# A change to a kernel

A Trainium2 kernel in Tile. Each change is traced through the code before it is run; then its result is given, and at the end why.

## The inputs

From the reference program:

~~~python
D_MODEL = 1024
BATCH = 1
SEQ = 256
DEPTH = 2
N_A_LAYERS = DEPTH // 2
N_B_LAYERS = DEPTH - N_A_LAYERS
A_HEADS = 8
A_HEAD_DIM = 128
A_WIDTH = A_HEADS * A_HEAD_DIM
A_CONV = 4
A_CHUNK = 64
B_HEADS = 16
B_GROUPS = 2
B_HPG = B_HEADS // B_GROUPS
B_HEAD_DIM = 64
B_WIDTH = B_HEADS * B_HEAD_DIM
N_BRANCH = 3
L_CMP = 32
CMP_STRIDE = 16
CMP_HIDDEN = 256
L_SLC = 64
N_SEL = 16
WINDOW = 512
Q_BLOCK = 64
NUM_BUCKETS = 32
MAX_DISTANCE = 128
EPS = 1e-6
NEG_INF = -1e30
SEL_BOOST = 1e9
CHUNK = 64
N_MIXERS = 2
N_SB_LAYERS = (DEPTH + 1) // 2
N_RG_LAYERS = DEPTH // 2
SB_HEADS = 16
SB_HEAD_DIM = D_MODEL // SB_HEADS
Q_BLOCK_2 = 128
RG_WIDTH = D_MODEL
RG_BLOCKS = 16
RG_BLOCK_DIM = RG_WIDTH // RG_BLOCKS
RG_CONV = 4
RG_C = 8.0
D_FF = 4 * D_MODEL
_drawn_inputs = setup_inputs
def setup_inputs(seed=0):
    out = dict(first_inputs(seed))
    for name, value in second_inputs(seed + 1).items():
        if name != "x":
            out[name + "_2"] = value
    return out
def setup_inputs(seed=0):
    import zlib
    import numpy as np
    out = dict(_drawn_inputs(seed))
    spreads = {}
    factors = {'rel_bias': 4.528,
     'ada_b': 2.994,
     'norm_g': 6.985,
     'a_onorm_g': 8.0,
     'kv_norm_g': 8.0,
     'cmp_pos_k': 8.0,
     'cmp_pos_v': 8.0,
     'cmp_k_w1': 4.197,
     'cmp_k_w2': 4.169,
     'norm_mix_2': 5.027,
     'norm_mlp_2': 3.659,
     'rg_conv_b_2': 5.342,
     'rg_b_a_2': 64.0,
     'rg_b_x_2': 49.05,
     'norm_final_2': 7.561}
    for name, (base, spread) in spreads.items():
        noise = np.random.default_rng([zlib.crc32(name.encode()), seed]).standard_normal(out[name].shape)
        drawn = base * np.exp(spread * noise) if base else spread * noise
        out[name] = __import__('jax').numpy.asarray(drawn.astype(out[name].dtype))
    for name, factor in factors.items():
        out[name] = (out[name] * factor).astype(out[name].dtype)
    return out
~~~

## The kernel

This version passes the check below. Parts that the changes do not touch are left out, as marked.

~~~python
import math
from contextlib import ExitStack
import numpy as np
import concourse.bass as bass
import concourse.tile as tile
from concourse import mybir
from concourse._compat import with_exitstack
F32 = mybir.dt.float32
F32R = mybir.dt.float32r
AF = mybir.ActivationFunctionType
OP = mybir.AluOpType
PSUM = bass.MemoryType.PSUM
DRAM = bass.MemoryType.DRAM
P = 128
T = 256
NB = 8
D = 1024
BIG = 1e30
EPS = 1e-6
NC = 15
_V = {}
def _vec_layout():
    at = 0
    for name, n in [
        ("ada_b0", 24), ("ada_b1", 24), ("norm_g0", 8), ("norm_g1", 8), ("kv_g", 8), ("final_g", 8),
        ("mix0", 8), ("mix1", 8), ("mlp0", 8), ("mlp1", 8), ("norm_final", 8), ("aconv", 96), ("rconv", 32),
        ("rconv_b", 8), ("rb_a", 8), ("rb_x", 8), ("lam", 8), ("onorm", 1), ("pos_k", 16), ("pos_v", 16),
        ("dt", 1), ("alog", 1),
    ]:
        _V[name] = (at, n)
        at += n
    return at
NV = _vec_layout()
_C = {}
def _const_layout():
    at = 0
    for name, n in [
        ("ident", 128), ("dmask", 128), ("lvl", 512), ("lv0", 32), ("bd32", 128), ("idp", 32), ("sel127", 128),
        ("flip", 128), ("rowmask", 1), ("sbmask", 384), ("lrev", 128),
    ]:
        _C[name] = (at, n)
        at += n
    return at
NCST = _const_layout()
def _consts():
    c = np.zeros((P, NCST), np.float32)
    def put(name, a):
        at, n = _C[name]
        c[:, at:at + n] = np.asarray(a, np.float32).reshape(P, n)
# ... lines 50 to 71 left out
def _bias_consts():
# ... lines 73 to 79 left out
    for k in range(384):
        if d[k] >= 0:
            c[b[k], k] = 1.0
        else:
            c[32:, k] = BIG
    return c
@with_exitstack
def block_kernel(ctx, tc, I, out, stop=None):
    nc = tc.nc
    pe, act, dve, pool, sync = nc.tensor, nc.scalar, nc.vector, nc.gpsimd, nc.sync
    cst = ctx.enter_context(tc.tile_pool(name="cst", bufs=1))
    wp = ctx.enter_context(tc.tile_pool(name="wp", bufs=4))
    xp = ctx.enter_context(tc.tile_pool(name="xp", bufs=2))
    sp = ctx.enter_context(tc.tile_pool(name="sp", bufs=2))
    psm = ctx.enter_context(tc.tile_pool(name="psm", bufs=2, space=PSUM))
    psd = ctx.enter_context(tc.tile_pool(name="psd", bufs=6, space=PSUM))
    dram = ctx.enter_context(tc.tile_pool(name="dram", bufs=1, space=DRAM))
    vec = cst.tile([P, NV], F32, name="vec")
    sync.dma_start(vec, I["vecs"])
    cc = cst.tile([P, NCST - 512], F32, name="cc")
    ones = cst.tile([P, P], F32, name="ones")
    pool.memset(ones, 1.0)
    def V(name, i=None):
        at, n = _V[name]
        return vec[:, at:at + n] if i is None else vec[:, at + i:at + i + 1]
    def C(name, a=0, n=None):
        at, m = _C[name]
        return cc[:, at + a:at + (m if n is None else a + n)]
    ident = C("ident")
    def bank():
        return psd.tile([P, 512], F32, name="bk")
    def load(name, u, p=None):
        raw = p.tile([P, D], F32, name="raw") if p else wp.tile([P, D], F32, name="raw", bufs=6)
        sync.dma_start(raw, I[name][u])
        return raw
    def split_w(raw_u, eng=None, p=wp):
        b = 4
        H = p.tile([P, 1024], F32R, name="wH", bufs=b)
        L = p.tile([P, 1024], F32R, name="wL", bufs=b)
        act.activation(H, raw_u, AF.Copy)
        (eng or dve).tensor_tensor(L, raw_u, H, OP.subtract)
        return H, L
    def units(name, us, on_pool=lambda u: False, ahead=1, raw=(), first=()):
        yield from first[:-ahead]
        q = list(first[-ahead:])
        for i, u in enumerate(us):
            q.append(split_w(raw[i] if i < len(raw) else load(name, u), pool if on_pool(u) else dve))
            if len(q) > ahead:
                yield q.pop(0)
        yield from q
    PE_ORDER = {mybir.EngineType.PE}
    early = []
    def ahead_of(name=None, us=()):
        if name:
            early.append([split_w(load(name, u), pool, wx) for u in us])
    clock = [0.0]
    queue = []
    def start(gen, wait=0.0):
        queue.append([clock[0] + wait, gen])
    def later(wait, cost, fn):
        def gen():
            fn()
            yield cost, None
        start(gen(), wait)
    def spend(cost):
        clock[0] += cost
        while queue:
            e = min(queue, key=lambda e: e[0])
            if e[0] > clock[0]:
                break
            cost, wait = next(e[1], (0.0, None))
            clock[0] += cost
            if wait is None:
                queue.remove(e)
            else:
                e[0] = clock[0] + wait
    def drain():
        while queue:
            spend(0.1)
    def proj(ps, W, X):
        for k in range(NB):
            proj_k(ps, W, X, k)
            spend(0.327)
    def proj_many(pss, Ws, X):
        for k in range(NB):
            for ps, W in zip(pss, Ws):
                proj_k(ps, W, X, k)
    def proj_k(ps, W, X, k, fresh=True, last=True):
        h, l = [w[:, k * P:(k + 1) * P] for w in W]
        xH, xL = X[0][k], X[1][k]
        pe.matmul(ps, h, xH, start=fresh and k == 0, stop=False)
        pe.matmul(ps, h, xL, start=False, stop=False)
        pe.matmul(ps, l, xH, start=False, stop=last and k == NB - 1)
    def split_x(x, k, g=None, tag="x"):
        H = xp.tile([P, T], F32R, name=f"{tag}H{k}")
        L = xp.tile([P, T], F32R, name=f"{tag}L{k}")
        if g is None:
            act.activation(H, x, AF.Copy)
            dve.tensor_tensor(L, x, H, OP.subtract)
        else:
            act.activation(H, x, AF.Copy, scale=g)
            dve.scalar_tensor_tensor(L, x, g, H, OP.mult, OP.subtract)
        return H, L
    def split_all(xs, g=None, tag="x"):
        r = [split_x(x, k, None if g is None else g(k), tag) for k, x in enumerate(xs)]
        return [a for a, _ in r], [b for _, b in r]
    def add_split(X, x, k, g=None):
        for a, b in zip(X, split_x(x, k, g)):
            a.append(b)
    def proj_t(ps, Ws, X, t, nk, n, u0=0, pin=False):
        for u, (H, L) in enumerate(Ws):
            for i in range(nk):
                k = (u0 + u) * nk + i
                h, l = H[:, i * n:(i + 1) * n], L[:, i * n:(i + 1) * n]
                s = slice(t * P, (t + 1) * P)
                first = pe.matmul(ps, X[0][k][:, s], h, start=(k == 0), stop=False)
                if pin and u + i == 0:
                    tc.keep_in_program_order(first)
                pe.matmul(ps, X[1][k][:, s], h, start=False, stop=False)
                pe.matmul(ps, X[0][k][:, s], l, start=False, stop=(k == NB - 1))
    class OutProj:
        def __init__(self, name, n=NB, on_pool=lambda u: False):
            self.u, self.n, self.k = units(name, range(n), on_pool), n, 0
            self.acc = None
        def step(self, y):
            if self.acc is None:
                self.acc = [p.tile([P, 512], F32, name=m).rearrange("p (a t) -> p a t", a=2)
                            for p, m in ((psm, "mm"), (psm, "mm"), (psd, "bk"), (psd, "bk"))]
            H, L = next(self.u)
            yH, yL = y
            end = self.k == self.n - 1
            for n in range(NB):
                o = self.acc[n // 2][:, n % 2, :]
                s = slice(n * P, (n + 1) * P)
                pe.matmul(o, H[:, s], yH, start=self.k == 0 and n % 2 == 0, stop=False)
                pe.matmul(o, H[:, s], yL, start=False, stop=False)
                pe.matmul(o, L[:, s], yH, start=False, stop=end and n % 2 == 1)
                spend(0.327)
            self.k += 1
        def out(self, n):
            return self.acc[n // 2][:, n % 2, :]
    def rsqrt(y, x, tag):
        n = int(np.prod(x.shape[1:]))
        t = sp.tile([P, 2, 16], F32, name=tag + "n")
        hx, t = t[:x.shape[0], 0, :n], t[:x.shape[0], 1, :n]
        if len(x.shape) == 3:
            hx, t = [v.rearrange("p (a b) -> p a b", a=x.shape[1]) for v in (hx, t)]
        i32 = mybir.dt.int32
# ... lines 228 to 230 left out
        for _ in range(3):
            if n <= 2:
# ... lines 233 to 235 left out
                for i in range(n):
                    c = slice(i, i + 1)
                    dve.scalar_tensor_tensor(y[:, c], t[:, c], 1.5, y[:, c], OP.add, OP.mult)
            else:
                dve.tensor_tensor(t, y, y, OP.mult)
                dve.tensor_tensor(t, t, hx, OP.mult)
                dve.scalar_tensor_tensor(y, t, 1.5, y, OP.add, OP.mult)
    def row_of(ps, col):
        return pe.transpose(ps, col.to_broadcast([P, P]), ident)
    class Stats:
        def __init__(self, n=1):
            self.ps = bank()[:, 0:2 * n].rearrange("p (t n) -> p t n", t=2)
            self.acc = []
        def square(self, x, k, g=1.0):
            s = xp.tile([P, T], F32, name=f"h{k}", bufs=1)
            act.activation(s, x, AF.Square, scale=g)
            if k:
                pool.tensor_tensor(self.acc[-1], self.acc[-1], s, OP.add)
            else:
                self.acc.append(s)
        def squares(self, xs, g=None):
            for k, x in enumerate(xs):
                self.square(x, k, g(k) if g else 1.0)
        def add(self, x, k):
            s = xp.tile([P, T], F32, name=f"h{k}", bufs=1)
            act.activation(s, x, AF.Square)
            for t in range(2):
                pe.matmul(self.ps[:, t, :], s[:, t * P:(t + 1) * P], ones[:, 0:1], start=k == 0 and t == 0, stop=k == NB - 1 and t == 1)
        def sums(self):
            for i, sq in enumerate(self.acc):
                for t in range(2):
                    pe.matmul(self.ps[:, t, i:i + 1], sq[:, t * P:(t + 1) * P], ones[:, 0:1], start=True, stop=True)
        def rstd_cols(self, tag):
            ms = sp.tile([P, 2], F32, name="ms")
            dve.tensor_scalar(ms, self.ps[:, :, 0], 1.0 / D, EPS, OP.mult, OP.add)
            rc = sp.tile([P, 2], F32, name=tag + "c")
            rsqrt(rc, ms, "ms")
            return rc
        def rstd(self, tag):
            rc = self.rstd_cols(tag)
            return rows_of(rc, tag), rc
    def rows_of(rc, tag):
        ps = psd.tile([P, T], F32, name="bk")
        for t in range(2):
            tc.keep_in_program_order(row_of(ps[:, t * P:(t + 1) * P], rc[:, t:t + 1]))
        r = sp.tile([P, T], F32, name=tag)
        act.activation(r, ps, AF.Copy)
        return r
    def lockstep(lanes, n=1):
        for _ in range(n):
            for l in list(lanes):
                if next(l, 1) == 1:
                    lanes.remove(l)
    def finish(xs):
        for k in range(NB):
            sync.dma_start(out[:, k, :], xs[k])
    def table(name):
        tc.keep_in_program_order(act.preload_act_table_set(name))
    table("natural_log_exp_and_others")
    crow = wp.tile([P, D], F32, name="raw", bufs=6)
    sync.dma_start(crow, I["c"].partition_broadcast(P))
    sil = cst.tile([P, D], F32, name="sil")
# ... lines 298 to 300 left out
    mods = [cst.tile([P, 24], F32, name=f"mod{l}") for l in range(2)]
    def ada(l, u, p=None):
        raw = load("ada", 24 * l + u, p)
        dve.tensor_tensor_reduce(out=raw, in0=raw, in1=sil, scale=1.0, scalar=V(f"ada_b{l}", u), op0=OP.mult, op1=OP.add,
                                 accum_out=mods[l][:, u:u + 1])
    def scale_(l, k):
        return mods[l][:, 2 * k:2 * k + 1]
    def shift_(l, k):
        return mods[l][:, 2 * k + 1:2 * k + 2]
    def gate_(l, k):
        return mods[l][:, 16 + k:17 + k]
    with ExitStack() as ph:
        ph.enter_context(tc.manual_schedule(engines={mybir.EngineType.PE, mybir.EngineType.SP}))
        dp = ph.enter_context(tc.tile_pool(name="dp", bufs=1))
        gs = dp.tile([P, NB], F32, name="gs")
        gb = dp.tile([P, NB], F32, name="gb")
        wba = dp.tile([P, NB, 64], F32, name="wba")
        with tc.tile_pool(name="ap", bufs=7) as ap:
            sync.dma_start(cc[:, 0:P], I["consts"][:, 0:P])
            x = []
            xa = xp.tile([P, NB, T], F32, name="r", bufs=1)
# ... lines 322 to 326 left out
            X = [], []
            for k in range(NB):
# ... lines 329 to 338 left out
                if k in (1, 2, 3):
                    for i in range(2):
                        u = len(w0)
                        w0.append(split_w(load("a_in", u), pool if i else dve, ap if u > 1 else wp))
                hk = xp.tile([P, T], F32, name=f"h{k}", bufs=1)
                pool.tensor_tensor(hk, x[k], rs, OP.mult)
                dve.scalar_tensor_tensor(gs[:, k:k + 1], scale_(0, k), 1.0, V("norm_g0", k), OP.add, OP.mult)
                act.activation(hk, hk, AF.Identity, bias=shift_(0, k), scale=gs[:, k:k + 1])
                add_split(X, hk, k)
                h.append(hk)
                if k == 3:
                    sync.dma_start(wba, I["w_ba"])
                for j in range(4) if k == 3 else [k] if k > 3 else []:
                    for i in range(6):
                        proj_k(ps0[i], w0[i], X, j, fresh=i % 2 == 0, last=i % 2 == 1)
                    pe.matmul(ba, wba[:, j, :], h[j], start=(j == 0), stop=(j == NB - 1))
            sync.dma_start(cc[:, P:], I["consts"][:, P:NCST - 512])
        order = list(range(24, 26)) + list(range(6, 24)) + list(range(26, 32))
        wu = units("a_in", order, on_pool=lambda u: True, raw=[load("a_in", u) for u in order[:6]])
        dq = ph.enter_context(tc.tile_pool(name="dq", bufs=2))
        coef = dp.tile([64, 1], F32, name="coef")
        lg = dp.tile([64, T], F32, name="lg")
        t1 = dp.tile([64, T], F32, name="lgt")
# ... lines 362 to 375 left out
        gcd = dram.tile([8, T], F32, name="gcd")
        sync.dma_start(gcd, lg[ar, :])
        E = dp.tile([P, 8, 2, P], F32, name="E")
        sync.dma_start(E, bass.AP(tensor=gcd[:].tensor, offset=gcd[:].offset, ap=[[0, P], [T, 8], [1, T]]))
        cb = dp.tile([P, 2, 64], F32, name="cb")
        gc = cb[:, :, 32:40]
        ngc = dp.tile([P, 2, 8], F32, name="ngc")
        eg = dp.tile([P, 8], F32, name="eg")
        egl = dp.tile([P, 8], F32, name="egl")
        fac = dp.tile([P, 2, 4, 2, 2], F32, name="fac")
        beta = dp.tile([P, 2, 8], F32, name="beta")
        pool.memset(fac, 128.0 ** -0.5)
        def decay():
            pcb = psd.tile([P, 2, 64], F32, name="bk")
# ... lines 390 to 398 left out
            pgl = psd.tile([P, 8], F32, name="bk")
# ... lines 400 to 404 left out
        awc = dp.tile([P, 96], F32, name="awc")
        dve.tensor_scalar(awc, V("aconv"), 0.5, None, OP.mult)
        ong = dp.tile([P, 1], F32, name="ong")
        dve.tensor_scalar(ong, V("onorm"), 0.5, None, OP.mult)
        qkv = {}
        oh = dp.tile([P, 4, 4], F32, name="oh")
        pool.memset(oh, 0.0)
        for i in range(4):
            pool.memset(oh[:, i, i:i + 1], 1.0)
        prow = {}
        def qkv_block(pr, i):
# ... lines 416 to 418 left out
            else:
                ps = psm.tile([P, T], F32, name="mm")
                proj(ps, next(wu), X)
            y = dq.tile([P, T], F32, name="cv", bufs=3)
            w = [awc[:, b + 24 * t:b + 24 * t + 1] for t in range(4)]
# ... lines 424 to 426 left out
            f = dq.tile([P, T], F32, name=f"qkv{i}", bufs=4 if i in (2, 3) else 2)
# ... lines 428 to 431 left out
            if i < 4:
                sq = dq.tile([P, T], F32, name="sq", bufs=3)
                act.activation(sq, f, AF.Square)
                def sums():
                    if i == 0:
                        prow[pr] = bank()
                    pe.matmul(prow[pr][0:4, 0:T], oh[:, i], sq, start=i == 0, stop=i == 3)
                    if i == 3:
                        start(prepare(pr, pr % 2), 0.5)
                later(4.5 if pr else 8.0, 0.43, sums)
        lv = C("lvl").rearrange("p (n b t) -> p n b t", n=4, b=4)
        bd32 = C("bd32").rearrange("p (b t) -> p b t", b=4)
        idp = C("idp")
        hc = [(h2, c) for h2 in range(2) for c in range(2)]
        def prepare(pr, lane):
# ... lines 447 to 449 left out
            col = dq.tile([P, 4, 2, 4], F32, name=f"col{lane}")
            rr, rf, xs = col[:, 0], col[:, 1], col[:, 2]
            nr = dq.tile([P, T], F32, name="sq", bufs=3)[0:4]
# ... lines 453 to 463 left out
            with tc.issue_after(last.ins):
                for d in hd:
                    pool.tensor_tensor(E[:, d], E[:, d], dm, OP.add)
                    for c in range(2):
                        act.activation(E[:, d, c], E[:, d, c], AF.Exp, bias=ngc[:, c, d:d + 1])
            yield 0.1, 3.5
            ma = dq.tile([P, 2, 2, 2, P], F32, name=f"ma{lane}")
            kq = dq.tile([P, 2, 2, 2, P], F32, name="kq", bufs=1)
# ... lines 472 to 481 left out
            rv = dq.tile([P, 2, 3, P], F32, name=f"rv{lane}")
# ... lines 483 to 498 left out
            q1 = dq.tile([P, 2, P], F32, name=f"q1{lane}")
# ... lines 500 to 503 left out
        def four(a):
            return a.unsqueeze(1).to_broadcast([P, 4, 32])
        def delta(pr, lane):
# ... lines 507 to 509 left out
            mb = dq.tile([P, 4, P], F32, name=f"mb{lane}", bufs=1)
            dve.tensor_tensor(mb, ma[:, :, :, 0, :].rearrange("p h c t -> p (h c) t"),
                              C("bd32").unsqueeze(1).to_broadcast([P, 4, P]), OP.mult)
            uc = dq.tile([P, 2, 4, 32], F32, name=f"qs{lane}", bufs=1)
# ... lines 514 to 520 left out
            for n in range(1, 5):
# ... lines 522 to 524 left out
                z = dq.tile([P, 4, 4, 32], F32, name=f"z{lane}", bufs=1)
# ... lines 526 to 535 left out
            pz = bank()[:, 0:P].rearrange("p (n t) -> p n t", n=4)
            for i, (h2, c) in enumerate(hc):
                for e, o in zip(ev, od):
                    pe.matmul(pz[o, i], ma[e, h2, c, 0, o], uc[e, 1, i], start=True, stop=True)
            z = dq.tile([P, 4, 64], F32, name=f"vn0{lane}", bufs=1)[:, :, 0:32]
            for o in od:
                act.activation(z[o], pz[o], AF.Copy)
            u = dq.tile([P, 4, P], F32, name=f"mb{lane}", bufs=1)
            ti = dq.tile([P, 4, 64], F32, name=f"S{lane}", bufs=1)[0:64]
# ... lines 545 to 558 left out
            pw = bank()[:, 0:T].rearrange("p (n t) -> p n t", n=4)
            for i, (h2, c) in enumerate(hc):
                pe.matmul(pw[64:128, i], ma[0:64, h2, c, 0, 64:128], ti[:, i], start=True, stop=True)
            w = dq.tile([P, 4, 64], F32, name=f"qs{lane}", bufs=1)
# ... lines 563 to 571 left out
            vn0 = dq.tile([P, 2, P], F32, name=f"vn0{lane}", bufs=1)
# ... lines 573 to 577 left out
            S = dq.tile([P, 2, P], F32, name=f"S{lane}", bufs=1)
# ... lines 579 to 585 left out
            r1 = dq.tile([P, 2, P], F32, name=f"z{lane}", bufs=1)
# ... lines 587 to 592 left out
            qs = dq.tile([P, 2, P], F32, name=f"qs{lane}", bufs=1)
# ... lines 594 to 599 left out
            vn1 = dq.tile([P, 2, P], F32, name=f"S{lane}", bufs=1)
# ... lines 601 to 607 left out
            o = dq.tile([P, 2, 3, P], F32, name=f"rv{lane}")[:, :, 0:2]
            ss = dq.tile([P, 2, 2, 2], F32, name=f"ss{lane}")
            act.activation(o[:, 0], po[:, 0], AF.Copy)
            dve.tensor_tensor(o[:, 1], po[:, 1], qs, OP.add)
            for c in range(2):
                for h2 in range(2):
                    act.activation(sp.tile([P, T], F32, name="sq")[:, 0:P], o[:, c, h2, :], AF.Square, accum_out=ss[:, 0, c, h2:h2 + 1])
# ... lines 615 to 626 left out
            oT = dq.tile([P, 2, T], F32, name=f"ma{lane}")
# ... lines 628 to 631 left out
        def z_block(hd):
            ps = psm.tile([P, T], F32, name="mm")
            proj(ps, next(wu), X)
            e = xp.tile([P, T], F32, name=f"h{hd}", bufs=1)
            act.activation(e, ps, AF.Tanh, scale=0.5)
            dve.scalar_tensor_tensor(e, e, 1.0, ps, OP.add, OP.mult)
            return e
        sz = []
        for pr in range(4):
            for i in range(6):
                qkv_block(pr, i)
                if pr == 0 and i < 2:
                    sz.append(z_block(i))
            if pr < 2:
                start(delta(pr, pr % 2))
        ys = []
        op = OutProj("a_out", on_pool=lambda u: True)
        def y_split():
            hd = len(ys)
            if hd < len(sz) and o_all[hd // 2] is not None:
                y = dq.tile([P, T], F32, name="cv", bufs=3)
                dve.tensor_tensor(y, o_all[hd // 2][:, hd % 2, :], sz[hd], OP.mult)
                ys.append(split_x(y, hd, ong))
        for hd in range(2, 8):
            sz.append(z_block(hd))
            y_split()
        for hd in range(8):
            while len(ys) <= hd:
                spend(0.1)
                y_split()
# ... lines 662 to 669 left out
        S = [], []
# ... lines 671 to 676 left out
    with ExitStack() as ph:
        np_ = ph.enter_context(tc.tile_pool(name="np", bufs=1))
        cs = ExitStack()
        cp = cs.enter_context(tc.tile_pool(name="cp", bufs=1))
        bc = cp.tile([48, 384], F32, name="bc")
        sync.dma_start(bc[0:32], I["bias_c"][0:32])
        rbm = cp.tile([16, 384], F32, name="rbm")
        sync.dma_start(rbm, I["bias_c"][32:48])
        rb = cp.tile([32, 16], F32, name="rb")
# ... lines 686 to 689 left out
        bd = dram.tile([16, 384], F32, name="bd")
        sync.dma_start(bd, rbm)
        Bn = np_.tile([P, 16, T], F32, name="Bn")
        for a in range(0, 16, 4):
            src = bd[a:a + 4, :]
            sync.dma_start(Bn[:, a:a + 4, :], bass.AP(tensor=src.tensor, offset=src.offset,
                                                      ap=[[1, P], [384, 4], [1, T]]))
        ku = units("kv_b", range(4), on_pool=lambda u: True)
        kps = [bank()[:, 0:T] for _ in range(4)]
        for i in (0, 2):
            proj_many(kps[i:i + 2], [next(ku), next(ku)], S)
            if i == 0:
                st.sums()
# ... lines 703 to 706 left out
        VV = np_.tile([P, 2, T], F32, name="VV")
        vu = list(units("kv_v", range(2), on_pool=lambda u: True))
        vps = [psm.tile([P, T], F32, name="mm") for _ in range(2)]
        rs, rc = st.rstd("rs")
        for t in range(2):
            proj_t(vps[t], vu, S, t, 4, T, pin=True)
        gs = np_.tile([P, NB], F32, name="gs")
        h = []
        X = [], []
        for k in range(NB):
            hk = xp.tile([P, T], F32, name=f"h{k}", bufs=1)
# ... lines 718 to 720 left out
            add_split(X, hk, k)
            h.append(hk)
        for t in range(2):
            act.activation(VV[:, t, :], vps[t], AF.Copy, scale=rc[:, t:t + 1])
        KK = cp.tile([P, 2, T], F32, name="KK")
# ... lines 726 to 728 left out
        def stack_k(x, name):
            H = [np_.tile(list(x.shape), F32R, name=f"{name}{g}") for g in range(2)]
            L = np_.tile(list(x.shape), F32R, name=f"{name}L")
            for g in range(2):
                act.activation(H[g][half[g]], x[half[g]], AF.Copy)
                act.activation(H[g][half[1 - g]], x[half[g]], AF.Copy)
                dve.tensor_tensor(L[half[g]], x[half[g]], H[g][half[g]], OP.subtract)
            return H, L
        def score(ps, q, g, k):
            pe.matmul(ps, q, k[0], start=True, stop=False)
            pe.matmul(ps, q[half[g]], k[1], start=False, stop=True)
        KH, KL = stack_k(KK, "KK")
        tk = [cp.tile([P, 2, T], F32, name=f"tk{i}") for i in range(2)]
        for i in range(2):
            for g in range(2):
                r = slice(64 * g, 64 * g + 64)
                dve.tensor_tensor(tk[i][0:64, g, :], kps[i][r], rs[r], OP.mult)
                dve.tensor_tensor(tk[i][64:128, g, 0:T - 1], kps[i][r, 1:], rs[r, 1:], OP.mult)
        kc = cp.tile([P, 16], F32, name="kc")
        pool.memset(kc, 0.0)
        vc = np_.tile([16, P], F32, name="vc")
        w2 = np_.tile([P, 2, 2, 64], F32, name="w2")
        sync.dma_start(w2, I["cmp_w2"])
        def compress(i):
            blk = cp.tile([P, 16, 2, 16], F32, name="blk", bufs=2)
            pool.memset(blk, 0.0)
            for g in range(2):
                tv = tk[i][:, g, :].rearrange("p (c i w) -> p i c w", i=8, w=2)
                for a in range(2):
                    pos = V("pos_v" if i else "pos_k")[:, 8 * a:8 * a + 8]
                    pool.tensor_tensor(blk[:, 8 * a:8 * a + 8, g, 0:NC], tv[:, :, a:a + NC, 0],
                                       pos.unsqueeze(2).to_broadcast([P, 8, NC]), OP.add)
            blk = blk.rearrange("p m g c -> p m (g c)")
            b2 = cp.tile([P, 16, 2, 32], F32R, name="b2", bufs=2)
            act.activation(b2[:, :, 0], blk, AF.Copy)
            dve.tensor_tensor(b2[:, :, 1], blk, b2[:, :, 0], OP.subtract)
            ps = bank()[0:64, 0:T]
            for u, (H, L) in enumerate(units("cmp_w1", range(4 * i, 4 * i + 4), on_pool=lambda u: u%2==0)):
                for m in range(4):
                    c = slice(m * T, m * T + T)
                    def high(**k):
                        pe.matmul(ps, b2[:, 4 * u + m].rearrange("p a c -> p (a c)"), H[:, c], **k)
                    if u + m == 0:
                        high(start=True, stop=False)
                    pe.matmul(ps[0:32], b2[:, 4 * u + m, 0], L[:, c], start=False, stop=False)
                    if u + m > 0:
                        high(start=False, stop=u + m == 6)
                yield 0.86, 3.0
            hd = cp.tile([32, T], F32, name="hd", bufs=2)
            act.activation(hd, ps[32:64], AF.Copy)
            dve.tensor_tensor(hd, hd, ps[0:32], OP.add)
            ht = cp.tile([32, T], F32, name="ht", bufs=2)
            act.activation(ht, hd, AF.Tanh, scale=0.5)
            dve.scalar_tensor_tensor(ht, ht, 1.0, hd, OP.add, OP.mult)
            yield 0.0, 2.2
            pht = bank().rearrange("p (a t) -> p a t", a=2)
            for hh in range(2):
                pe.transpose(pht[:, hh, 0:32], ht[:, hh * P:hh * P + P], ident[0:32, 0:32])
            hs = cp.tile([P, 2, 32], F32, name="hs", bufs=2)
            act.activation(hs, pht[:, :, 0:32], AF.Copy)
            yield 0.2, 0.6
            pc = bank()
            for g in range(2):
                for hh in range(2):
                    b = hs[:, hh, g * 16:g * 16 + NC]
                    if i == 0:
                        pe.matmul(pc[64 * g:64 * g + 64, 0:NC], w2[:, 0, hh, :], b, start=(hh == 0), stop=(hh == 1))
                    else:
                        pe.matmul(pc[0:NC, 64 * g:64 * g + 64], b, w2[:, 1, hh, :], start=(hh == 0), stop=(hh == 1))
            if i == 0:
                act.activation(kc[:, 0:NC], pc[:, 0:NC], AF.Copy, scale=0.5)
                kcs.extend(stack_k(kc, "kc"))
            else:
                act.activation(vc[0:NC], pc[0:NC, 0:P], AF.Copy, scale=0.5)
            yield 0.9, None
        wg = cp.tile([P, NB, 48], F32, name="wg")
        sync.dma_start(wg, I["w_gate"])
        G = np_.tile([P, 2, 3, 16], F32, name="G")
        def gates():
            pg = bank()
            for t in range(2):
                for k in range(NB):
                    pe.matmul(pg[:, 48 * t:48 * t + 48], h[k][:, t * P:(t + 1) * P], wg[:, k, :],
                              start=(k == 0), stop=(k == NB - 1))
            gr = cp.tile([P, 96], F32, name="gr")
            act.activation(gr, pg[:, 0:96], AF.Copy)
            yield 3.4, 0.6
            pg = bank()
            pe.matmul(pg[:, 0:96], C("flip"), gr, start=True, stop=True)
            act.activation(G.rearrange("p t b h -> p (t b h)"), pg[:, 0:96], AF.Tanh, scale=0.5)
            dve.tensor_scalar(G, G, 1.0, 0.25, OP.add, OP.mult)
            dve.tensor_scalar(G[:, 0, 0, :], G[:, 0, 0, :], C("rowmask"), None, OP.mult)
            yield 0.2, None
        kcs = []
        seq = [0, 1, 2, 3]
        for j in range(NB):
            seq.extend(range(8 + 3 * j, 11 + 3 * j))
            if j < 4:
                seq.append(4 + j)
        bu = units("b_in", seq, ahead=1, on_pool=lambda u: False)
        q = []
        def query():
            j = len(q)
            ps = psm.tile([P, T], F32, name="mm")
            proj(ps, next(bu), X)
            qj = [np_.tile([P, T], F32R, name=f"q{j}{g}") for g in range(2)]
            for g in range(2):
                a, b, c = [v.rearrange("p (t x) -> p t x", t=2) for v in (qj[g][half[g]], qj[g][half[1 - g]], ps[half[g]])]
                act.activation(a, c[:, :, ::-1], AF.Copy, scale=-0.125)
                dve.scalar_tensor_tensor(b, c[:, :, ::-1], -0.125, a, OP.mult, OP.subtract)
            q.append(qj)
        ph.enter_context(tc.manual_schedule(engines=PE_ORDER))
        start(compress(0), 2.0)
        for j in range(4):
            query()
            if j == 1:
                start(compress(1), 2.0)
            if j == 2:
                start(gates(), 0.0)
        drain()
        cs.close()
        nq = ph.enter_context(tc.tile_pool(name="nq", bufs=2))
        y_all = [None] * NB
        flip = C("flip")
        def heads(j):
            N0 = nq.tile([P, 2, 288], F32, name="N0")
            N1 = nq.tile([P, 2, 512], F32, name="N1")
            st = nq.tile([P, 2, 2, 2, 3], F32, name="st")
            mn, sm = st[:, 0], st[:, 1]
            Pv = []
            for g in range(2):
                hd = 8 * g + j
# ... lines 861 to 866 left out
                B = Bn[:, hd, :]
# ... lines 868 to 872 left out
                ]
                Pv.append(pv)
                for t in range(2):
                    for b in range(3):
# ... lines 877 to 886 left out
            for g in range(2):
                for t in range(2):
                    for b in range(3):
                        n = Pv[g][t][b][0]
                        (dve if t else pool).tensor_scalar(n, n, sm[:, g, t, b:b + 1], None, OP.mult)
            yield 1.1, 9
            pts = []
            for g in range(2):
                pt = nq.tile([P, 2, 384], F32, name="pt")
                pc_ = nq.tile([16, T], F32, name="pc")
                for b in range(2):
# ... lines 898 to 903 left out
                    if b == 0:
                        act.activation(pt[:, b, :], tb[:, 0:384], AF.Copy)
                    else:
                        dve.tensor_copy(pt[:, b, :], tb[:, 0:384])
                    act.activation(pc_[0:n, b * P:b * P + P], tb[0:n, 384:512], AF.Copy)
                pts.append((pt, pc_))
                yield 0.9, 0.8
            oA, oB = bank().rearrange("p (a t) -> p a t", a=2), bank()
            for g in range(2):
                r = slice(64 * g, 64 * g + 64)
                pt, pc_ = pts[g]
                for b in range(2):
                    v0, v1 = VV[:, 0, b * P + 64 * g:b * P + 64 * g + 64], VV[:, 1, b * P + 64 * g:b * P + 64 * g + 64]
                    pe.matmul(oA[r, b, 0:P], v0, pt[:, b, 0:P], start=True, stop=True)
                    pe.matmul(oA[r, b, P:T], v0, pt[:, b, P:T], start=True, stop=False)
                    pe.matmul(oA[r, b, P:T], v1, pt[:, b, T:], start=False, stop=True)
                pe.matmul(oB[r, 0:P], vc[0:7, r], pc_[0:7, 0:P], start=True, stop=True)
                pe.matmul(oB[r, P:T], vc[0:NC, r], pc_[0:NC, P:T], start=True, stop=True)
                if g == 0:
                    yield 1.1, 0.6
            y = nq.tile([P, T], F32, name="y")
            t1 = nq.tile([P, T], F32, name="yt")
            dve.tensor_tensor(y, oA[:, 0, :], sz[j][1], OP.mult)
            dve.tensor_tensor(t1, oA[:, 1, :], sz[j][2], OP.mult)
            pool.tensor_tensor(y, y, t1, OP.add)
            dve.tensor_tensor(t1, oB[:, 0:T], sz[j][0], OP.mult)
            pool.tensor_tensor(y, y, t1, OP.add)
            y_all[j] = split_x(y, j)
            yield 1.1, None
        sz = []
        for j in range(NB):
            start(heads(j))
            zz = []
            for b in range(3):
                ps = psm.tile([P, T], F32, name="mm")
                proj(ps, next(bu), X)
                e = nq.tile([P, T], F32, name=f"sz{b}")
                act.activation(e, ps, AF.Tanh, scale=0.5)
                dve.scalar_tensor_tensor(e, e, 1.0, ps, OP.add, OP.mult)
                zz.append(e)
                if b == 2:
                    sz.append(zz)
            if j < 4:
                query()
            ada(1, 16 + j)
        op = OutProj("b_out")
        while op.k < 8:
            while y_all[op.k] is None:
                spend(0.1)
            op.step(y_all[op.k])
        drain()
        st = Stats(2)
        fg = np_.tile([P, NB], F32, name="fg")
        dve.tensor_tensor(fg, V("final_g"), V("mix0"), OP.mult)
        S = [], []
        for k in range(NB):
            dve.scalar_tensor_tensor(x[k], op.out(k), gate_(1, k), x[k], OP.mult, OP.add)
            add_split(S, x[k], k, fg[:, k:k + 1])
            st.square(x[k], k)
        st.squares(x, lambda k: V("final_g", k))
    if stop == "B":
        return finish(x)
    wx = ctx.enter_context(tc.tile_pool(name="wx", bufs=4))
    with ExitStack() as ph:
        np_ = ph.enter_context(tc.tile_pool(name="bp", bufs=1))
        nq = ph.enter_context(tc.tile_pool(name="bq", bufs=2))
        cm = np_.tile([P, 512], F32, name="cm")
        sync.dma_start(cm, I["consts"][:, NCST - 512:])
        sbmask, lrev = cm[:, 0:384], cm[:, 384:]
        VV = np_.tile([P, 2, D], F32, name="VV")
        vps = []
        for c in range(2):
            ps = [bank() if c else psm.tile([P, 512], F32, name="mm") for _ in range(2)]
            for u, W in enumerate(units("sb_v", range(4 * c, 4 * c + 4))):
                for t in range(2):
                    proj_t(ps[t], [W], S, t, 2, 512, u)
            vps.append(ps)
            if c == 0:
                st.sums()
        nn = sp.tile([P, 4, 2], F32, name="nn")
# ... lines 984 to 999 left out
        y_all = [None] * NB
        su = units("sb_qk", range(16))
        table("natural_log_exp_and_others")
        sp8 = cst.tile([P, 2, NB], F32, name="sp8")
# ... lines 1004 to 1009 left out
        def sb_heads(j, q, k):
            zm = nq.tile([P, 2, 384], F32, name="zm")
            sf = nq.tile([P, 2, 384], F32, name="sf")
# ... lines 1013 to 1024 left out
            for g in range(2):
                rb_ = bank()
                pe.matmul(rb_[:, 0:384], lrev, sf[:, g, :], start=True, stop=False)
                pe.matmul(rb_[:, P:T], ones, sf[:, g, T:], start=False, stop=True)
                dve.tensor_tensor(zm[:, g, :], zm[:, g, :], rb_[:, 0:384], OP.subtract)
            act.activation(zm, zm, AF.Exp)
            yield
            ob = bank()
            for g in range(2):
# ... lines 1034 to 1036 left out
                pe.matmul(ob[r, 0:P], v0, zm[:, g, 0:P], start=True, stop=True)
                pe.matmul(ob[r, P:T], v0, zm[:, g, P:T], start=True, stop=False)
                pe.matmul(ob[r, P:T], v1, zm[:, g, T:], start=False, stop=True)
            y_all[j] = split_x(ob[:, 0:T], j)
        lanes = []
        for j in range(NB):
            qk = []
            for i in range(2):
                ps = psm.tile([P, T], F32, name="mm")
                proj(ps, next(su), S)
                f = nq.tile([P, T], F32, name=f"qk{i}", bufs=3)
                dve.scalar_tensor_tensor(f, ps, 1.0 if i else 0.125, rs, OP.mult, OP.mult)
                qk.append(f)
                lockstep(lanes, 1)
            lanes.append(sb_heads(j, *qk))
        ahead_of("mlp1_0", range(4))
        op = OutProj("sb_o")
# ... lines 1054 to 1060 left out
        S = [], []
# ... lines 1062 to 1067 left out
    def mlp(l, S, st, g_next, *then):
        nf = 32
        with tc.tile_pool(name=f"mp{l}", bufs=2) as mp, tc.manual_schedule(engines=PE_ORDER):
            w1u = units(f"mlp1_{l}", range(4, nf), first=early.pop())
            ps = [bank()[:, 0:T] for _ in range(3)]
            proj_many(ps, [next(w1u) for _ in range(3)], S)
            st.sums()
            rc = st.rstd_cols("rs")
            ps.append(bank()[:, 0:T])
            proj(ps[3], next(w1u), S)
            r = rows_of(rc, "rs")
            op = OutProj(f"mlp2_{l}", nf)
            us = []
            def square(ps):
                re = mp.tile([P, T], F32, name="re")
                u = mp.tile([P, T], F32, name="u")
                dve.tensor_tensor(re, ps, r, OP.mult)
                dve.scalar_tensor_tensor(u, re, 0.0, re, OP.max, OP.mult)
                uH = mp.tile([P, T], F32R, name="uH", bufs=6)
                uL = mp.tile([P, T], F32R, name="uL", bufs=6)
                act.activation(uH, u, AF.Copy)
                dve.tensor_tensor(uL, u, uH, OP.subtract)
                us.append((uH, uL))
            for f in range(4, nf):
                p = bank()[:, 0:T]
                proj(p, next(w1u), S)
                if f == 4:
                    for q in ps:
                        square(q)
                op.step(us.pop(0))
                square(p)
                if f == nf - 6:
                    ahead_of(*then)
            for u in us:
                op.step(u)
            st = Stats()
            S = [], []
            for k in range(NB):
                dve.tensor_tensor(x[k], op.out(k), x[k], OP.add)
                if g_next:
                    add_split(S, x[k], k, V(g_next, k))
                else:
                    st.add(x[k], k)
            if g_next:
# ... lines 1112 to 1116 left out
    with ExitStack() as ph:
        np_ = ph.enter_context(tc.tile_pool(name="rp", bufs=1))
        nq = ph.enter_context(tc.tile_pool(name="rq", bufs=2))
        bdw = [np_.tile([P, NB, P], F32, name=f"bd{i}") for i in range(2)]
        for i in range(2):
            sync.dma_start(bdw[i], I["rg_bd"][i])
        hb = np_.tile([P, 2, NB], F32, name="hb")
        dve.tensor_scalar(hb[:, 0], V("rb_a"), 0.5, None, OP.mult)
        dve.tensor_scalar(hb[:, 1], V("rb_x"), 0.5, None, OP.mult)
        ph.enter_context(tc.manual_schedule(engines=PE_ORDER))
        ru = units("rg_in", list(range(9, 16, 2)) + list(range(0, 16, 2)), on_pool=lambda u: u != 9, first=early.pop())
        first = [bank()[:, 0:T] for _ in range(3)]
        proj_many(first, [next(ru) for _ in range(3)], S)
        st.sums()
        rc = st.rstd_cols("rs")
        first.append(bank()[:, 0:T])
        proj(first[3], next(ru), S)
        rs = rows_of(rc, "rs")
        bt, y_all = [None] * NB, [None] * NB
        def evacuate(ps):
            xr = nq.tile([P, T], F32, name="xr", bufs=6)
            dve.tensor_tensor(xr, ps, rs, OP.mult)
            return xr
        def recurrent(k, xr, wait):
            at = _V["rconv"][0] + k
            w = [vec[:, at + 8 * t:at + 8 * t + 1] for t in range(4)]
            xc = nq.tile([P, T], F32, name="xc", bufs=4)
# ... lines 1144 to 1146 left out
            def gates():
                pr = bank().rearrange("p (a t) -> p a t", a=2)
                ri = nq.tile([P, 2, T], F32, name="ri")
                for a in range(2):
                    pe.matmul(pr[:, a, :], bdw[a][:, k, :], xc, start=True, stop=True)
                for a in range(2):
                    act.activation(ri[:, a, :], pr[:, a, :], AF.Tanh, bias=hb[:, a, k:k + 1], scale=0.5)
                wv = nq.tile([P, T], F32, name="wv")
                a_ = np_.tile([P, T], F32, name=f"a{k}")
                dve.tensor_scalar(wv, ri[:, 0, :], 1.0, sp8[:, 1, k:k + 1], OP.add, OP.mult)
                act.activation(a_, wv, AF.Exp, scale=-1.0)
                act.activation(wv, wv, AF.Tanh)
                m_ = np_.tile([P, T], F32, name=f"m{k}")
                last[0] = act.activation(m_, a_, AF.Square)
                dve.scalar_tensor_tensor(m_, m_, 1.0, wv, OP.add, OP.mult)
                b_ = np_.tile([P, T], F32, name=f"b{k}")
                dve.scalar_tensor_tensor(b_, ri[:, 1, :], 1.0, xc, OP.add, OP.mult)
                bt[k] = a_, m_, b_
            later(wait, 0.87, gates)
        def scan(k):
            a_, m_, b_ = bt[k]
            with tc.issue_after(last[0].ins):
                last[0] = act.activation(m_, m_, AF.Sqrt, scale=0.0625)
            dve.tensor_tensor(b_, b_, m_, OP.mult)
            dve.tensor_tensor_scan(b_, a_, b_, 0.0, OP.mult, OP.add)
        def gelu(k, u):
            t1 = nq.tile([P, T], F32, name="t1")
            act.activation(t1, u, AF.Square)
            dve.tensor_scalar(t1, t1, 0.044715, 1.0, OP.mult, OP.add)
            dve.tensor_tensor(t1, t1, u, OP.mult)
            with tc.issue_after(last[0].ins):
                act.activation(t1, t1, AF.Tanh, scale=math.sqrt(2.0 / math.pi))
            dve.scalar_tensor_tensor(u, t1, 1.0, u, OP.add, OP.mult)
            b_ = bt[k][2]
            dve.tensor_tensor(u, b_, u, OP.mult)
            y_all[k] = split_x(u, k)
        last = [None]
        xrs = [evacuate(p) for p in first]
        for k in range(4, NB):
            ps = psm.tile([P, T], F32, name="mm")
            proj(ps, next(ru), S)
            xrs.append(evacuate(ps))
            for i in (2 * k - 8, 2 * k - 7):
                recurrent(i, xrs[i], 4.5)
        ahead_of("mlp1_1", range(4))
        us = []
        op = OutProj("rg_o")
        for k in range(NB):
            ps = psm.tile([P, T], F32, name="mm")
            proj(ps, next(ru), S)
            us.append(evacuate(ps))
            if k == 3:
                drain()
                for i in range(NB):
                    scan(i)
                for i in range(k):
                    gelu(i, us[i])
            if k >= 3:
                gelu(k, us[k])
        for k in range(NB):
            op.step(y_all[k])
        st = Stats()
        S = [], []
# ... lines 1210 to 1221 left out
    for k in range(NB):
        (pool if k in (3, 7) else dve).tensor_tensor(x[k], x[k], rs, OP.mult)
    for k in range(0, NB, 2):
        (act if k % 4 else sync).dma_start(out[:, k:k + 2, :], xa[:, k:k + 2, :])
def _pack_b(w):
    k, n = w.shape
    return w.reshape(k // P, P, n // P, P).transpose(2, 1, 0, 3).reshape(n // P, P, k)
def _fm(v):
    return np.asarray(v).reshape(-1, P).T
def pack(inp):
    g = {k: np.asarray(v) for k, v in inp.items()}
    A = {}
    A["x"] = g["x"][0].T.reshape(NB, P, T).transpose(1, 0, 2)
    vecs = np.zeros((P, NV), np.float32)
    def put(name, a):
        at, n = _V[name]
        vecs[:a.shape[0], at:at + n] = a
    for l in range(2):
        put(f"ada_b{l}", _fm(g["ada_b"][l])[:, [x for k in range(NB) for x in (8 + k, k)] + list(range(16, 24))])
        put(f"norm_g{l}", _fm(g["norm_g"][l]))
        put(f"mix{l}", _fm(g["norm_mix_2"][l]))
# ... lines 1243 to 1263 left out
    A["bias_c"] = _bias_consts()
    order = [x for k in range(NB) for x in (8 + k, k)] + list(range(16, 24))
    cols = np.concatenate([np.arange(P * x, P * x + P) for x in order])
    A["ada"] = g["ada_w"][:, :, cols].transpose(0, 2, 1).reshape(48, P, D)
# ... lines 1268 to 1277 left out
    def pack_t(w, kb):
        n = D // kb
        w = w.reshape(NB // kb, kb, P, w.shape[1] // n, n).transpose(3, 0, 2, 1, 4)
        return w.reshape(-1, P, D)
    w = g["kv_w"]
    col = lambda i: w[:, i * P:(i + 1) * P]
    A["kv_b"] = _pack_b(np.concatenate([col(0), col(1), col(2), col(4)], 1))
    A["kv_v"] = pack_t(np.concatenate([col(3), col(5)], 1), 4)
# ... lines 1286 to 1293 left out
    blk = lambda i, j: qz[i][:, j * P:(j + 1) * P]
# ... lines 1295 to 1305 left out
        for hd in range(16):
# ... lines 1307 to 1314 left out
def kernel(**inputs):
    import concourse.bacc as bacc
    from concourse.bass_utils import run_bass_kernel_spmd
    arrays = pack(inputs)
    nc = bacc.Bacc("TRN2", target_bir_lowering=False, num_devices=1)
    I = {k: nc.dram_tensor(k, a.shape, mybir.dt.from_np(a.dtype), kind="ExternalInput").ap() for k, a in arrays.items()}
    out = nc.dram_tensor("out", (P, NB, T), F32, kind="ExternalOutput").ap()
    with tile.TileContext(nc, schedule_with_timeline_sim=True) as tc:
        block_kernel(tc, I, out)
    r = run_bass_kernel_spmd(nc, [arrays], core_ids=[0])
    y = r.results[0]["out"]
    return np.ascontiguousarray(y.transpose(1, 0, 2).reshape(D, T).T).reshape(1, T, D)
~~~

## The check

Each version is built for the chip and then run in the instruction-level simulator with its race detector on. The run must end, and the outputs must be finite and agree with the reference within bounds. A version can fail by a data race, a semaphore race, a deadlock, NaN or inf, wrong values, a read of memory that it has not written, or a refusal by the build. The simulator fills memory that was never written with NaN and refuses most reads of bytes that still belong to an earlier tile. Tile gives a tile its slot at its first write; tiles of one tag take their slots in the order in which the code first writes them, while other ready work may be reordered; a deadlock over slots is found when the kernel is built. The race detector takes semaphore waits and drains, with what follows from them, as order. Queue order serves between TensorE's matmuls and transposes, except in the row-tile case below; on another engine it does not order a compute instruction's write after an earlier compute instruction's read, whatever the distance. It also counts as data races, when nothing orders them, two engines on one PSUM bank and 32-partition quadrant, reads included; two matmuls from different row tiles of one tiling mode into one bank and quadrant; and two Pool instructions in which different Q7 cores both read or both write the same 16 partitions, the cores being counted from each operand's start partition. A wait on an engine's compute instruction covers its earlier compute instructions. Most reads of SBUF or PSUM bytes last written under another tensor's name are refused, padding included.

## Change 1, to the kernel above

~~~diff
--- before.py
+++ after.py
@@ -112,18 +112,17 @@
         raw = p.tile([P, D], F32, name="raw") if p else wp.tile([P, D], F32, name="raw", bufs=6)
         sync.dma_start(raw, I[name][u])
         return raw
-    def split_w(raw_u, eng=None, p=wp):
-        b = 4
+    def split_w(raw_u, eng=None, p=wp, b=4):
         H = p.tile([P, 1024], F32R, name="wH", bufs=b)
         L = p.tile([P, 1024], F32R, name="wL", bufs=b)
         act.activation(H, raw_u, AF.Copy)
         (eng or dve).tensor_tensor(L, raw_u, H, OP.subtract)
         return H, L
-    def units(name, us, on_pool=lambda u: False, ahead=1, raw=(), first=()):
+    def units(name, us, on_pool=lambda u: False, ahead=1, raw=(), first=(), **k):
         yield from first[:-ahead]
         q = list(first[-ahead:])
         for i, u in enumerate(us):
-            q.append(split_w(raw[i] if i < len(raw) else load(name, u), pool if on_pool(u) else dve))
+            q.append(split_w(raw[i] if i < len(raw) else load(name, u), pool if on_pool(u) else dve, **k))
             if len(q) > ahead:
                 yield q.pop(0)
         yield from q
@@ -750,7 +749,7 @@
         w2 = np_.tile([P, 2, 2, 64], F32, name="w2")
         sync.dma_start(w2, I["cmp_w2"])
         def compress(i):
-            blk = cp.tile([P, 16, 2, 16], F32, name="blk", bufs=2)
+            blk = cp.tile([P, 16, 2, 16], F32, name="blk")
             pool.memset(blk, 0.0)
             for g in range(2):
                 tv = tk[i][:, g, :].rearrange("p (c i w) -> p i c w", i=8, w=2)
@@ -759,11 +758,11 @@
                     pool.tensor_tensor(blk[:, 8 * a:8 * a + 8, g, 0:NC], tv[:, :, a:a + NC, 0],
                                        pos.unsqueeze(2).to_broadcast([P, 8, NC]), OP.add)
             blk = blk.rearrange("p m g c -> p m (g c)")
-            b2 = cp.tile([P, 16, 2, 32], F32R, name="b2", bufs=2)
+            b2 = cp.tile([P, 16, 2, 32], F32R, name=f"b2")
             act.activation(b2[:, :, 0], blk, AF.Copy)
             dve.tensor_tensor(b2[:, :, 1], blk, b2[:, :, 0], OP.subtract)
             ps = bank()[0:64, 0:T]
-            for u, (H, L) in enumerate(units("cmp_w1", range(4 * i, 4 * i + 4), on_pool=lambda u: u%2==0)):
+            for u, (H, L) in enumerate(units("cmp_w1", range(4 * i, 4 * i + 4), on_pool=lambda u: u%4>1, ahead=2, p=cp, b=3)):
                 for m in range(4):
                     c = slice(m * T, m * T + T)
                     def high(**k):
@@ -773,18 +772,18 @@
                     pe.matmul(ps[0:32], b2[:, 4 * u + m, 0], L[:, c], start=False, stop=False)
                     if u + m > 0:
                         high(start=False, stop=u + m == 6)
-                yield 0.86, 3.0
-            hd = cp.tile([32, T], F32, name="hd", bufs=2)
+                yield 0.86, 2.0
+            hd = cp.tile([32, T], F32, name="hd")
             act.activation(hd, ps[32:64], AF.Copy)
             dve.tensor_tensor(hd, hd, ps[0:32], OP.add)
-            ht = cp.tile([32, T], F32, name="ht", bufs=2)
+            ht = cp.tile([32, T], F32, name="ht")
             act.activation(ht, hd, AF.Tanh, scale=0.5)
             dve.scalar_tensor_tensor(ht, ht, 1.0, hd, OP.add, OP.mult)
             yield 0.0, 2.2
             pht = bank().rearrange("p (a t) -> p a t", a=2)
             for hh in range(2):
                 pe.transpose(pht[:, hh, 0:32], ht[:, hh * P:hh * P + P], ident[0:32, 0:32])
-            hs = cp.tile([P, 2, 32], F32, name="hs", bufs=2)
+            hs = cp.tile([P, 2, 32], F32, name="hs")
             act.activation(hs, pht[:, :, 0:32], AF.Copy)
             yield 0.2, 0.6
             pc = bank()
@@ -820,11 +819,11 @@
             dve.tensor_scalar(G[:, 0, 0, :], G[:, 0, 0, :], C("rowmask"), None, OP.mult)
             yield 0.2, None
         kcs = []
-        seq = [0, 1, 2, 3]
+        seq = list(range(5))
         for j in range(NB):
             seq.extend(range(8 + 3 * j, 11 + 3 * j))
-            if j < 4:
-                seq.append(4 + j)
+            if j < 3:
+                seq.append(5 + j)
         bu = units("b_in", seq, ahead=1, on_pool=lambda u: False)
         q = []
         def query():
@@ -838,11 +837,11 @@
                 dve.scalar_tensor_tensor(b, c[:, :, ::-1], -0.125, a, OP.mult, OP.subtract)
             q.append(qj)
         ph.enter_context(tc.manual_schedule(engines=PE_ORDER))
-        start(compress(0), 2.0)
-        for j in range(4):
+        start(compress(0), 2)
+        for j in range(5):
             query()
             if j == 1:
-                start(compress(1), 2.0)
+                start(compress(1))
             if j == 2:
                 start(gates(), 0.0)
         drain()
@@ -943,7 +942,7 @@
                 zz.append(e)
                 if b == 2:
                     sz.append(zz)
-            if j < 4:
+            if j < 3:
                 query()
             ada(1, 16 + j)
         op = OutProj("b_out")
~~~

### Trace

1. The diff, hunk by hunk.
- `split_w(raw_u, eng=None, p=wp, b=4)`: the buffer count becomes an argument. Tags `wH` and `wL` are 4096 bytes per partition each.
- `units(..., **k)`: passes `p` and `b` on to `split_w`.
- `blk` and `b2` drop `bufs=2` and take the default of pool `cp`.
- The `cmp_w1` units: Pool split for `u%4>1`, `ahead=2`, `p=cp`, `b=3`.
- The yield after each unit goes from `0.86, 3.0` to `0.86, 2.0`. `hd`, `ht` and `hs` drop `bufs=2`.
- `seq` now begins with five query units, followed by `5 + j` for `j < 3`.
- The loop makes five queries before `drain()`, `compress(1)` starts with wait 0, and the later loop queries for `j < 3`.

2. Arguments of `units`. With `first=()` and `ahead=2`, both `first[:-2]` and `first[-2:]` are empty. Other callers pass no extra keyword, so `**k` is empty and `split_w` keeps `p=wp, b=4`. The inner `def high(**k)` is a separate scope. In `compress`, the first `next` makes splits 0, 1 and 2 and then yields split 0. The second makes split 3 and yields split 1. The tail yields splits 2 and 3. All four units come out once, in order.

3. Slots within one `compress` alone. Split 3 takes the slot of split 0, one of three. Its tile is created only after the body for `u = 0` has emitted its matmuls, since the generator resumes at the next trip. Those readers stand earlier on PE, so one lane alone does not block on `wH` or `wL`.

4. Query order. `seq` is 0..4, then 8,9,10, 5, 11,12,13, 6, 14,15,16, 7, 17 and so on. The consumer takes five queries, then three z units and one query for j = 0, 1, 2, then z units only. The counts are 5 + 3 = 8 queries and 24 z units. `heads(j)` for j = 5 needs q[5], appended after j = 0. The indices agree.

5. Space. Question: does `cp` still fit? The new wH/wL slots add 2 * 3 * 4096 = 24576 bytes; the single-buffered tiles save 2048 + 4096 + 1024 + 1024 + 256 = 8448.
- `cst`: about 11040 (vec 1280, cc 4896, ones 512, sil 4096, mods 192, sp8 64).
- `wp`: 24576 + 32768 = 57344.
- `xp`: 32768 + 8192 + 8192 = 49152.
- `sp`: about 4600 from printed tiles.
- `np`: 16384 + 2048 + 6144 + 192 + 512 + 1024 + 384 + 16384 + 64 = 43136.
- `cp`: bc 1536, rbm 1536, rb 64, KK 2048, tk 4096, kc 64, blk 2048, b2 4096, hd 1024, ht 1024, hs 256, wg 1536, gr 384, plus 24576, giving 44288.
The sum is 209560 bytes. The Trainium skill's SBUF page gives about 208 KiB usable, which is 212992. The printed tiles fit with some 3.4 KiB left; tiles on left-out lines cannot be added, so space stays a small open risk.

6. The single buffer of `b2`. `cp` is opened by `tc.tile_pool(name="cp", bufs=1)`, and `name=f"b2"` gives one tag for both calls of `compress`. Thus `compress(0)` and `compress(1)` share one slot. Does `compress(1)` emit a reader of its `b2` before `compress(0)` has emitted its last reader? The clock decides, so it is run by hand, with 0 at `start(compress(0), 2)`. Earlier generators feed `o_all` and are consumed before this phase; nothing printed in this phase calls `start` earlier.

7. Query 0 spends 0.327 eight times. After six spends the clock is 1.962. After the seventh it is 2.289, past 2, so `compress(0)` runs its first segment: `blk`, `b2`, three splits, the matmuls for `u = 0`, and `yield 0.86, 2.0`. The clock becomes 3.149 and the entry 5.149. The eighth spend gives 3.476.
Query 1 reaches 5.438 at its sixth spend. `compress(0)` resumes, makes split 3 and emits the matmuls for `u = 1`. The clock becomes 6.298 and its entry 8.298. Two more spends give 6.952.

8. With j == 1, `start(compress(1))` enters at 6.952. The first spend of query 2 brings the clock to 7.279. The minimum entry is `compress(1)` at 6.952, ahead of 8.298, so `compress(1)` runs its first segment now. It writes its own `b2` by `act.activation(b2[:, :, 0], blk, AF.Copy)` and emits `pe.matmul(ps, b2[:, 4 * u + m]...)` for `u = 0`. At this moment `compress(0)` has emitted only `u = 0` and `u = 1`. Its matmuls for `u = 2` and `u = 3`, which read `b2[:, 8..15]` of the first tile, are emitted afterwards.

9. Can the late readers move ahead on PE? `ph.enter_context(tc.manual_schedule(engines=PE_ORDER))` stands before `start(compress(0), 2)`, so PE keeps the emitted order here. The cycle is then:
- the first write of `compress(1)`'s `b2` waits for the only slot, held by `compress(0)`'s `b2`;
- that slot is released after the `u = 3` matmuls of `compress(0)`;
- those stand on PE behind the `u = 0` matmuls of `compress(1)`;
- those read `compress(1)`'s `b2`, which has no slot yet.
Before the change the second slot from `bufs=2` broke this cycle for the two lanes.

10. Remaining tiles. `blk` has readers only on ScalarE and VectorE, all emitted in the same segment, so its slot is freed. For `wH` and `wL`, the splits of `compress(1)` follow tiles 0..3 of `compress(0)`. Its first split takes the slot of tile 1, whose readers are already emitted; the second takes the slot of tile 2, read only later on PE, but the `u = 0` matmuls of `compress(1)` do not read that split. This tag adds no cycle at that point. `hd`, `ht` and `hs` are used only after the four units, later than the cycle of step 9. New Pool subtractions read and write SBUF only, which is legal for that engine.

11. Weighing. The interleaving of step 8 follows from printed costs, with wide margin: `compress(0)` would need two more units before 7.279 and its next entry is 8.298. The slot cycle holds on every schedule that keeps PE order, and is expected to be found when the kernel is built. Space is the only rival, and the printed sum stays under the limit. The forecast is a deadlock over the `b2` slot.

Verdict before the run: it deadlocks (chance of passing: 4 in 100).

### Result

The version deadlocked.

~~~text
DeadlockException: Deadlock detected!
Tile wH_3514 (needed by I-3516, InstActivation from kernel.py::118) is waiting for a slot of tag 'wH' (without tag= or offset=, a tile's tag is its name) of pool 'cp' (bufs=3); all of that tag's slots are held by wH_3414, wH_3462, wH_3508.
Tile b2_3502 (needed by I-3503, InstActivation from kernel.py::762) is waiting for a slot of tag 'b2' (without tag= or offset=, a tile's tag is its name) of pool 'cp' (bufs=1); all of that tag's slots are held by b2_3396.
Tile wH_3753 (needed by I-3755, InstActivation from kernel.py::118) is waiting for a slot of tag 'wH' (without tag= or offset=, a tile's tag is its name) of pool 'wp' (bufs=4); all of that tag's slots are held by wH_3438, wH_3489, wH_3592, wH_3680.
Tile raw_3916 (needed by I-3917, InstDMACopy from kernel.py::113) is waiting for a slot of tag 'raw' (without tag= or offset=, a tile's tag is its name) of pool 'wp' (bufs=6); all of that tag's slots are held by raw_3512, raw_3518, raw_3552, raw_3751, raw_3848, raw_3882.
If the tiles on a line above must be live at the same time, raise bufs= for their tag or give some of them another tag.
  line 1321, in kernel: with tile.TileContext(nc, schedule_with_timeline_sim=True) as tc:
~~~

## Trying a fix

Steps 8 and 9 found this fault: the message's b2_3502 is the tile of `compress(1)`, and b2_3396, in the only slot, is that of `compress(0)`. The 'cp' `wH` line and both 'wp' lines are work stalled with them. Delaying the second start needs no space.

~~~diff
--- before.py
+++ after.py
@@ -842,5 +842,5 @@
             query()
             if j == 1:
-                start(compress(1))
+                start(compress(1), 6.0)
             if j == 2:
                 start(gates(), 0.0)
~~~

Entry moves from 6.952 to 12.952, while `compress(0)` reaches `u = 3` with entry 11.447, so all its `b2` readers precede the second lane's matmuls on PE. Its four weight tiles then have their readers emitted too, and `ht` and `hs` of the first lane are read before the second needs them. No byte is added, so the printed 209560 stands; left-out tiles and the 3.4 KiB margin are the main risk, a small one. Chance of passing: 87 in 100.

The patched version passed the check.

The run confirms that entry 12.952, behind `compress(0)`'s 11.447, removes the cycle and that space fits; the patched version was not run on a chip. This cures the fault. It gives up the zero wait of `start(compress(1))`, even against the earlier 2.0, and the overlap of the two lanes' unit matmuls. Another place is `name=f"b2{i}"`, whose 4096 bytes bring step 5's 209560 to 213656, above 212992.

## Why change 1 failed

A tile's slot is freed only after its last reader, and PE runs in emitted order under `manual_schedule(engines=PE_ORDER)`. A second tile with one slot therefore needs every PE reader of the first emitted before its own. The rule rests on the stated Tile behaviour and the message. Before the change, the second slot from `bufs=2` on `b2` protected the overlap.

On a chip. The build stops while the instructions are being ordered, so no program exists and nothing reaches a chip.

The trace in hindsight. Steps 8 and 9 decided it: the clock interleaving, then the `b2` slot cycle. Step 10 also foresaw the wait of `compress(1)`'s second split on a tile read later on PE, and rightly said that it closes no cycle by itself. The space doubt of step 5 is settled by the patched version, which keeps the same `cp` tiles and slot counts and passed. Step 6's claim that no earlier generator remains queued rested partly on left-out lines.

To carry over. When a change to `bufs=` leaves one slot for a tile inside a generator of which two instances can run interleaved, run the clock by hand and check that the first instance's last reader is emitted before the second instance's first reader on an engine kept in program order.
